# A change to a kernel

A Trainium2 kernel in Tile. Each change is traced through the code before it is run; then its result is given, and at the end why.

## The inputs

From the reference program:

~~~python
D_MODEL = 1024
BATCH = 1
SEQ = 256
DEPTH = 2
N_MIXERS = 2
N_META = 16
D_FF = 2816
CONV_WIDTH = 3
HEAD_DIM = 64
V_DIM = 2 * HEAD_DIM
N_HEADS = D_MODEL // (2 * HEAD_DIM)
ROT_DIM = HEAD_DIM // 4
ROPE_THETA = 500000.0
Q_BLOCK = 128
FRONT_PAD = Q_BLOCK - N_META
N_CONV_LAYERS = (DEPTH + N_MIXERS - 1) // N_MIXERS
N_ATTN_LAYERS = DEPTH // N_MIXERS
NORM_EPS = 1e-6
SUBLN_EPS = 1e-5
NEG_INF = -1e30
DEPTH_2 = 1
HEAD_DIM_2 = 128
DSA_HEADS = 4
MOBA_HEADS = 4
IDX_HEADS = 8
IDX_DIM = 64
DSA_TOPK_MAX = 256
MOBA_BLOCK = 256
MOBA_TOPK = 3
D_FF_2 = -(-8 * D_MODEL // 768) * 256
ROPE_THETA_2 = 10000.0
EPS = 1e-6
NEG = -1e30
DSA_Q_BLOCK = 128
MOBA_Q_BLOCK = 32
DSA_W = DSA_HEADS * HEAD_DIM_2
MOBA_W = MOBA_HEADS * HEAD_DIM_2
IN_SIZES = (DSA_W, DSA_W, DSA_W, IDX_HEADS * IDX_DIM, IDX_DIM, IDX_HEADS,
            MOBA_W, MOBA_W, MOBA_W, D_MODEL, D_MODEL)
IN_W = sum(IN_SIZES)
N_MOD = 6
_drawn_inputs = setup_inputs
def setup_inputs(seed=0):
    out = dict(first_inputs(seed))
    for name, value in second_inputs(seed + 1).items():
        if name != "x":
            out[name + "_2"] = value
    return out
def setup_inputs(seed=0):
    import zlib
    import numpy as np
    out = dict(_drawn_inputs(seed))
    spreads = {}
    factors = {'attn_subln_g': 4.648,
     'ln_ffn2': 3.121,
     'b_mod_2': 3.16,
     'g_mix_norm_2': 8.0,
     'g_ffn_norm_2': 6.875,
     'g_q_dsa_2': 8.0,
     'g_k_dsa_2': 8.0,
     'g_q_moba_2': 8.0,
     'g_k_moba_2': 8.0}
    for name, (base, spread) in spreads.items():
        noise = np.random.default_rng([zlib.crc32(name.encode()), seed]).standard_normal(out[name].shape)
        drawn = base * np.exp(spread * noise) if base else spread * noise
        out[name] = __import__('jax').numpy.asarray(drawn.astype(out[name].dtype))
    for name, factor in factors.items():
        out[name] = (out[name] * factor).astype(out[name].dtype)
    return out
~~~

## The kernel

This version passes the check below. Parts that the changes do not touch are left out, as marked.

~~~python
import math
from contextlib import ExitStack
import numpy as np
import concourse.bass as bass
import concourse.tile as tile
from concourse import mybir
from concourse._compat import with_exitstack
F32 = mybir.dt.float32
F32R = mybir.dt.float32r
BF = mybir.dt.bfloat16
AF = mybir.ActivationFunctionType
ALU = mybir.AluOpType
AX = mybir.AxisListType
D = 1024
DT = D // 128
SEQ = 256
META = 16
TOK = SEQ + META
# ... lines 19 to 21 left out
EPS = 1e-6
# ... lines 23 to 39 left out
def a_order(kind):
    ncols, kts, first = A_STAGES[kind]
# ... lines 42 to 51 left out
def a_depth(kind, c):
    kts = A_STAGES[kind][1]
    return kts[c % len(kts)]
A_STAGES = {
    "gu": (2 * FT, (DT,), 4),
    "down": (DT, (FT,), 1),
    "conv_in": (3 * DT, (DT,), 4),
    "conv_out": (DT, (DT,), 2),
# ... lines 60 to 72 stand in the diff
    if kind == "b2":
        return B_UNITS + 1
    return len(a_order(kind)) // 16
STD_UNITS = sum(stage_units(k) for k, _ in SEQUENCE) - 1
@with_exitstack
def block_kernel(ctx, tc, a, out):
    nc = tc.nc
    V, S, G, P = nc.vector, nc.scalar, nc.gpsimd, nc.tensor
    const = ctx.enter_context(tc.tile_pool(name="const", bufs=1))
    wp = ctx.enter_context(tc.tile_pool(name="wp", bufs=LOOK + 1))
    big = ctx.enter_context(tc.tile_pool(name="big", bufs=1))
    sc = ctx.enter_context(tc.tile_pool(name="sc", bufs=2))
    sm = ctx.enter_context(tc.tile_pool(name="sm", bufs=4))
    pp = ctx.enter_context(tc.tile_pool(name="pp", bufs=8, space=bass.MemoryType.PSUM))
    ctx.enter_context(tc.manual_schedule())
    def bank(name="bank"):
        return pp.tile([128, 512], F32, tag="ps", name=name)
    cols = const.tile([128, NCOLS], F32, name="cols")
    ident = const.tile([128, 128], F32, name="ident")
    identb = const.tile([128, 128], BF, name="identb")
    ones = const.tile([128, 1], F32, name="ones")
    half = const.tile([128, 4], F32, name="half")
    tri = const.tile([128, 128], F32, name="tri")
    trib = const.tile([128, 128], BF, name="trib")
    h = const.tile([128, DT, TOK], F32, name="h")
    warm = const.tile([128, 256], F32R, name="warm")
# ... lines 99 to 104 stand in the diff
    nc.sync.dma_start(cols, a["cols"])
    loads = []
    stage_base = []
    u = 0
    std = 0
    nmod = 0
# ... lines 111 to 117 stand in the diff
                std += 1
            u += 1
            if kind == "down" and i in (0, 1, 2, 4, 5, 6) and nmod < 24:
                loads.append(("m", nmod, nmod))
                nmod += 1
    raws = {}
    st = {"dma": 0, "use": 0, "part": 0, "slot": 0, "lo": None}
    whi, wlo = {}, {}
    macc = {}
    csil = const.tile([128, DT], F32, name="csil")
    def push_dma(to=None):
        while st["dma"] < len(loads) and st["dma"] < st["use"] + RAW:
            i = st["dma"]
            kind, _, src = loads[i]
            r = wp.tile([128, 2048], F32, tag="raw", name="raw", bufs=RAW)
# ... lines 133 to 146 left out
    def later(d, fn):
        seq[0] += 1
        pending.append((st["slot"] + d, seq[0], fn))
    def mod_finish(j):
        acc = macc.pop(j)
        def go():
            p = bank("pmod")
            for i in range(2):
                P.transpose(p[:, i * 128:(i + 1) * 128], acc[:, 0, i * 128:(i + 1) * 128], ident)
            for i in range(2):
                S.activation(p[:, i * 128:(i + 1) * 128], p[:, i * 128:(i + 1) * 128], AF.Copy,
                             accum_out=modT[:, 2 * j + i:2 * j + i + 1])
            G.tensor_tensor(modT[:, 2 * j:2 * j + 2], modT[:, 2 * j:2 * j + 2], col("bmod", 2 * j, 2), op=ALU.add)
# ... lines 160 to 170 left out
    def split_part(limit):
# ... lines 172 to 174 left out
        kind, uu, _ = loads[st["use"]]
# ... lines 176 to 179 left out
        if kind == "m":
            if part == 0:
                macc[uu] = sc.tile([128, 2, 256], F32, tag="macc", name="macc")
# ... lines 183 to 196 left out
        if part == 0:
            whi[uu] = wp.tile([128, 2048], F32R, tag="whi", name="whi")
            wlo[uu] = wp.tile([128, 2048], F32R, tag="wlo", name="wlo")
        s = slice(part * n // np_, (part + 1) * n // np_)
        hi, lo = whi[uu], wlo[uu]
# ... lines 202 to 204 left out
        def go():
            V.tensor_tensor(lo[:, s], r[:, s], hi[:, s], op=ALU.subtract)
            if last:
                advance()
# ... lines 209 to 215 left out
    def slot(quiet=False):
        st["slot"] += 1
        g = st["slot"]
        due = sorted(p for p in pending if p[0] <= g)
        for p in due:
            pending.remove(p)
            p[2]()
        if quiet or g % 4:
            return
        uu, off = divmod(g, 16)
        nxt = loads[st["use"]] if st["use"] < len(loads) else None
        if off in (4, 12):
            if not (nxt and nxt[0] == "m"):
                split_part(uu + LOOK)
        elif nxt and (nxt[0] == "m" or nxt[1] < uu + LOOK):
            split_part(uu + LOOK)
    def flush():
        while pending:
            pending.sort()
            pending.pop(0)[2]()
    def ready(uu):
        while st["use"] < len(loads) and (loads[st["use"]][0] == "m" or loads[st["use"]][1] <= uu):
            if loads[st["use"]][0] == "m" and uu in whi:
                break
            split_part(uu)
    def mm3(p, wh, wl, xh, xl, first, last):
        P.matmul(p, lhsT=wh, rhs=xh, start=first, stop=False)
        P.matmul(p, lhsT=wh, rhs=xl, start=False, stop=False)
        P.matmul(p, lhsT=wl, rhs=xh, start=False, stop=last)
    def stage_a(si, xh, xl, n_of, done, tail=None):
        kind, _ = SEQUENCE[si]
        order = a_order(kind)
        base = stage_base[si]
        ps = {}
        late = []
        for i, (c, k) in enumerate(order):
            kt = a_depth(kind, c)
            uu, j = base + i // 16, i % 16
# ... lines 254 to 276 left out
    OFFS = {TOK: ((0, 0, 16), (16, 16, 128), (144, 144, 128)), SEQ: ((0, 0, 128), (128, 128, 128))}
    def keep_warm(n):
        p = bank("pwarm")
        for _ in range(n):
            P.matmul(p[:, 0:256], lhsT=warm[:, 0:128], rhs=warm, start=True, stop=True)
    def col_sums(p, t, T, first, last):
        for j, (o, _, _) in enumerate(OFFS[T]):
            P.matmul(p[:, j:j + 1], lhsT=t[:, o:o + 128], rhs=ones, start=first and j == 0,
                     stop=last and j == len(OFFS[T]) - 1, skip_group_check=True)
    def stat_fin(p, T, scale, eps):
        n = len(OFFS[T])
        v = sm.tile([128, 4], F32, tag="stv", name="stv")
        V.tensor_scalar(v[:, :n], p[:, :n], scale, eps, op0=ALU.mult, op1=ALU.add)
        r = sm.tile([128, 4], F32, tag="str", name="str")
        G.tensor_tensor(r[:, :n], v[:, :n], half[:, :n], op=ALU.pow)
        return r
    def stat_cols(parts, T, scale, eps):
        p = bank("pst")
        for i, t in enumerate(parts):
            col_sums(p, t, T, i == 0, i == len(parts) - 1)
        return stat_fin(p, T, scale, eps)
    def stat_bcast(r, T):
        p = bank("pbc")
        for j, (_, d, _) in enumerate(OFFS[T]):
            P.transpose(p[:, d:d + 128], r[:, j:j + 1].to_broadcast([128, 128]), ident)
        return p
    def split_xk(xh, xl, hv, k, gname):
        S.activation(xh[:, k], hv[:, k], AF.Copy, scale=col(gname, k))
        V.scalar_tensor_tensor(xl[:, k], hv[:, k], col(gname, k), xh[:, k], op0=ALU.mult, op1=ALU.subtract)
    def square_into(acc, hv, k, T, eng):
        if k == 0:
            S.activation(acc[:, :T], hv[:, 0], AF.Square)
        else:
            q = sc.tile([128, TOK], F32, tag="sq", name="sq", bufs=3)
            S.activation(q[:, :T], hv[:, k], AF.Square)
# ... lines 312 to 317 stand in the diff
        X = {}
        def done(c, p):
            if c == 0:
                S.activation(acc[:, :T], p[:, :T], AF.Square)
            else:
                q = sc.tile([128, TOK], F32, tag="sq", name="sq", bufs=3)
                S.activation(q[:, :T], p[:, :T], AF.Square)
                if c == DT - 1:
                    X["q"] = q
                    V.tensor_scalar(fg[:, c], p[:, :T], pcol(c), None, op0=ALU.mult)
                    return
                later(2, lambda: V.tensor_tensor(acc[:, :T], acc[:, :T], q[:, :T], op=ALU.add))
            S.activation(fg[:, c], p[:, :T], AF.Copy, scale=pcol(c))
# ... lines 331 to 337 stand in the diff
            keep_warm(9)
            r = stat_fin(X["p"], T, 1.0 / D, EPS)
            pb = stat_bcast(r, T)
            keep_warm(12)
# ... lines 342 to 394 stand in the diff
            S.activation(b[:, :T], p[:, :T], AF.Copy)
            R["b"] = b
            if need_r2:
# ... lines 398 to 404 stand in the diff
        return lambda c, k, xh, xl: (xh[:, k], xl[:, k], T)
    def split_out(dh, dl, z, scale=None):
        if scale is None:
            S.activation(dh, z, AF.Copy)
            V.tensor_tensor(dl, z, dh, op=ALU.subtract)
# ... lines 410 to 421 stand in the diff
            if c % 2 == 0:
                keep[m] = p
                return
# ... lines 425 to 445 stand in the diff
    G.memset(ones, 1.0)
    wz = sc.tile([128, 256], F32, tag="gs", name="wz")
    G.memset(wz, 0.0)
    V.tensor_copy(warm, wz)
    S.activation(csil, col("c", 0, DT), AF.Silu)
    nc.gpsimd.dma_start(ident, a["ident"])
    nc.gpsimd.dma_start(tri, a["tri"])
    xh = big.tile([128, DT, TOK], F32R, tag="xh", name="xh")
    xl = big.tile([128, DT, TOK], F32R, tag="xl", name="xl")
    for k in range(DT):
        split_xk(xh, xl, h, k, "f100")
# ... lines 457 to 459 left out
    for k in range(DT):
        square_into(a0, h, k, TOK, G)
        if k % 2:
            split_part(1)
    R = deferred(a0, TOK)
    G.tensor_copy(identb, ident)
    G.tensor_copy(trib, tri)
    for l in range(2):
        for i, p_ in enumerate(("f1", "mx", "f2")):
            G.tensor_scalar(post[:, l, i], col(f"{p_}{l}1", 0, DT), 1.0 if p_ == "mx" else 0.5, None, op0=ALU.mult)
    def pcol(l, i):
# ... lines 471 to 477 stand in the diff
    zh, zl = z2[:, 0], z2[:, 1]
    keep = {}
    def conv_done(c, p):
        m = c // 3
# ... lines 482 to 485 left out
        t = sc.tile([128, TOK], F32, tag="gs", name="cv")
        uu_ = sc.tile([128, TOK], F32, tag="us", name="uu")
        y = sc.tile([128, TOK], F32, tag="sg", name="yy")
        b = sc.tile([128, TOK], F32, tag="pn", name="bb", bufs=3)
        V.tensor_tensor(t, pc_[:, :TOK], R["b2"], op=ALU.mult)
        V.tensor_tensor(uu_, px_[:, :TOK], t, op=ALU.mult)
        S.activation(y, uu_, AF.Copy, scale=col("cw2", m))
        V.tensor_tensor(b, pb_[:, :TOK], R["b"], op=ALU.mult)
        later(2, lambda: conv2(m, y, uu_, b))
    def conv2(m, y, uu_, b):
        V.scalar_tensor_tensor(y[:, 1:], uu_[:, :TOK - 1], col("cw1", m), y[:, 1:], op0=ALU.mult, op1=ALU.add)
        V.scalar_tensor_tensor(y[:, 2:], uu_[:, :TOK - 2], col("cw0", m), y[:, 2:], op0=ALU.mult, op1=ALU.add)
        V.tensor_tensor(y, b, y, op=ALU.mult)
        S.activation(zh[:, m], y, AF.Copy)
        later(2, lambda: V.tensor_tensor(zl[:, m], y, zh[:, m], op=ALU.subtract))
    stage_a(2, xh, xl, plain(TOK), conv_done)
# ... lines 502 to 514 stand in the diff
    tabs = mx.tile([128, 6, TOK], F32, name="tabs")
    rot, rr = tabs[:, 0:2], tabs[:, 2:6]
    nc.gpsimd.dma_start(rot, a["rot"])
# ... lines 518 to 522 left out
    def attn_consts():
        t = at2.tile([128, 64], F32, tag="l64", name="l64")
        l2 = sm.tile([128, 4], F32, tag="l2", name="l2")
# ... lines 526 to 530 left out
        V.tensor_tensor(l2[:, 0:1], l2[:, 3:4], l2[:, 2:3], op=ALU.subtract)
        V.tensor_scalar(lamc, l2[:, 0:1], -LAMBDA_INIT, None, op0=ALU.add)
        V.tensor_scalar(subg, col("sub"), 1.0 - LAMBDA_INIT, None, op0=ALU.mult)
# ... lines 534 to 538 left out
    def head(hd):
        X = {}
# ... lines 541 to 554 left out
            vr = sc.tile([128, TOK], F32, tag="gs", name="vr")
# ... lines 556 to 571 left out
        def s_sc(c):
# ... lines 573 to 575 left out
            if c == 0:
                X["mx"] = sm.tile([128, 4], F32, tag="mx", name="mx")
                X["sum"] = sm.tile([128, 4], F32, tag="sum", name="sum")
                X["e"] = at2.tile([128, 2, 144 + 272], F32, tag="ee", name="ee")
# ... lines 580 to 607 left out
        def s_pv():
# ... lines 609 to 615 left out
            q = sc.tile([128, TOK], F32, tag="sq", name="sq", bufs=3)
# ... lines 617 to 624 left out
            for j in range(2):
                S.activation(o[:, j * 128:(j + 1) * 128], p[:, j * 128:(j + 1) * 128], AF.Copy,
                             scale=r[:, j:j + 1])
# ... lines 628 to 633 left out
        def got(i, p):
            later(1, lambda: (s_q, s_k, s_v)[i](p))
            if i == 2:
                when = (6, 10, 12, 20, 32, 39, 47) if hd < HEADS - 1 else (5, 7, 9, 15, 23, 29, 37)
                for d, f in zip(when, (s_vt, lambda: s_sc(0), lambda: s_sc(1), s_a, s_at, s_pv, s_ot)):
                    later(d, f)
        return got
    heads = {}
    def qkv_done(c, p):
        hd, i = divmod(c, 3)
# ... lines 644 to 646 left out
    def qkv_n(c, k, xh_, xl_):
        if c % 3 == 0:
            return xh_[:, k, META:], xl_[:, k, META:], SEQ
        return xh_[:, k], xl_[:, k], TOK
    stage_a(8, xh, xl, qkv_n, qkv_done)
    hx = h[:, :, META:]
# ... lines 653 to 692 stand in the diff
    at2 = sp.enter_context(tc.tile_pool(name="b2s", bufs=2))
    pre = mx.tile([128, 10, 128], F32, tag="bra", name="pre")
    rot2 = pre[:, 0:4].rearrange("p (f c) d -> p f c d", f=2)
    grow = pre[:, 4:8]
    roti = pre[:, 8:10].rearrange("p f (c d) -> p f c d", c=2)
    kiT = mx.tile([128, SEQ], F32, name="kiT")
    wi = mx.tile([128, 2, 8], F32, name="wi")
# ... lines 700 to 714 stand in the diff
    oh, ol = o2[:, 0], o2[:, 1]
    def idx_rope(dst, src, nh, c):
        n = nh * 64
        ck = roti[:, 0, c][:, None, :].to_broadcast([128, nh, 64])
        t = sc.tile([128, 256], F32, tag="gs", name="it")
# ... lines 720 to 722 left out
        t2 = sc.tile([128, 256], F32, tag="us", name="it2")
        d4 = t2[:, :n].rearrange("p (h f d) -> p h f d", f=2, d=32)
        for f in range(2):
            sk = roti[:, 1, c, 32 * f:32 * f + 32][:, None, :].to_broadcast([128, nh, 32])
            V.tensor_tensor(d4[:, :, f], s4[:, :, 1 - f], sk, op=ALU.mult)
        V.tensor_tensor(dst, t[:, :n], t2[:, :n], op=ALU.add)
    def qi_done(uq, c, p):
        t = at2.tile([128, 256], F32, tag="os", name="qr")
        idx_rope(t, p[:, 0:256], 4, c)
        def tr():
            q = bank("pqi")
            for j in range(2):
                P.transpose(q[:, j * 128:(j + 1) * 128], t[:, j * 128:(j + 1) * 128], ident)
# ... lines 736 to 751 stand in the diff
        V.tensor_scalar(wi[:, c], p[:, 64:72], IDX_SCALE, None, op0=ALU.mult)
        G.tensor_copy(t[:, 1], t[:, 0])
        def tr():
            q = bank("pki")
# ... lines 756 to 762 stand in the diff
        acc = sc.tile([128, TOK], F32, tag=("rb", "rb2")[c], name="iacc", bufs=1)
        accs[c] = acc
        def pair(j):
            for b in range(2):
                p = bank("pix")
                P.matmul(p[:, 0:n], lhsT=qiT[64 * b:64 * b + 64, j, c * 128:(c + 1) * 128],
                         rhs=kiT[64 * b:64 * b + 64, 0:n], start=True, stop=True)
                r = sc.tile([128, TOK], F32, tag="sq", name="ir", bufs=3)
                S.activation(r[:, :n], p[:, :n], AF.Relu)
                w = wi[:, c, 2 * j + b:2 * j + b + 1]
                if j == 0 and b == 0:
                    V.tensor_scalar(acc[:, :n], r[:, :n], w, None, op0=ALU.mult)
                else:
                    V.scalar_tensor_tensor(acc[:, :n], r[:, :n], w, acc[:, :n], op0=ALU.mult, op1=ALU.add)
        for j in range(4):
            later(1 + 3 * j + c, lambda j=j: pair(j))
        later(14 + 3 * c, lambda: topk(c))
    def topk(c):
        n = 128 * (c + 1)
        acc = accs.pop(c)
# ... lines 783 to 794 left out
            t = sc.tile([128, TOK], F32, tag="sq", name="tm", bufs=3)
# ... lines 796 to 802 left out
    def qk_done(gi, dst, c, p):
        q = sc.tile([128, TOK], F32, tag="sq", name="sq", bufs=3)
# ... lines 805 to 811 left out
        def ro():
            t = sc.tile([128, 256], F32, tag="gs", name="qn")
# ... lines 814 to 816 left out
            t2 = sc.tile([128, 256], F32, tag="us", name="qt2")
# ... lines 818 to 826 left out
            def tr():
# ... lines 828 to 834 left out
    def b_head(hd, q, k, v, dsa):
        X = {}
# ... lines 837 to 853 left out
        def s_n():
            e = X["e"]
            r = sm.tile([128, 2], F32, tag="rcp", name="rc2")
            V.reciprocal(r, X["su"])
            for c, s in ((0, slice(0, 128)), (1, slice(128, 384))):
                V.tensor_scalar(e[:, s], e[:, s], r[:, c:c + 1], None, op0=ALU.mult)
        def s_t():
            p = bank("pbt")
            for j in range(3):
                P.transpose(p[:, j * 128:(j + 1) * 128], X["e"][:, j * 128:(j + 1) * 128], ident)
            t = at2.tile([128, 384], F32, tag="ee", name="et2")
            S.activation(t, p[:, 0:384], AF.Copy)
            X["t"] = t
        def s_pv():
            p = bank("pbo")
            P.matmul(p[:, 0:256], lhsT=v[:, 0], rhs=X["t"][:, 0:256], start=True, stop=False)
            P.matmul(p[:, 128:256], lhsT=v[:, 1], rhs=X["t"][:, 256:384], start=False, stop=True)
            split_out(oh[:, hd], ol[:, hd], p[:, 0:256])
        return s_sc, s_n, s_t, s_pv
# ... lines 873 to 886 stand in the diff
                key = (n[0], bu)
                if c == 0:
                    XT[key] = at2.tile([128, 2, SEQ], F32, tag=n[0] + "T", name=n[0] + "T")
                qk_done(2 * br + (n[0] == "k"), XT[key], c, p)
            else:
                if c == 0:
                    XT["v", bu] = at2.tile([128, 2, 2, 128], F32, tag="vT", name="vT")
                v = XT["v", bu]
                S.activation(v[:, :, c], p[:, 0:256].rearrange("p (h d) -> p h d", h=2), AF.Copy)
                if c == 1:
                    k_, q_ = XT["k", bu - 2], XT["q", bu - 1]
                    hp = (bu - 3) // 3
                    for i in range(2):
                        wait = 10 if br else 14
                        steps = b_head(2 * hp + i, q_[:, i], k_[:, i], v[:, i], br == 0)
# ... lines 902 to 1001 stand in the diff
    return w.reshape(k // 128, 128, n // 128, 128)
def _pack(kind, cols):
    t = np.stack([cols[c][k] for c, k in a_order(kind)])
    return np.ascontiguousarray(t.reshape(-1, 16, 128, 128).transpose(0, 2, 1, 3)).reshape(-1, 128, 2048)
def _col_list(w):
    t = _tiles(w)
    return [t[:, :, c, :] for c in range(t.shape[2])]
def _interleave(*ws):
    ls = [_col_list(w) for w in ws]
    return [l[i] for i in range(len(ls[0])) for l in ls]
# ... lines 1012 to 1017 left out
def _arrays(i):
    A = {}
    h = np.concatenate([i["meta_tokens"], i["x"][0]], axis=0)
# ... lines 1021 to 1038 left out
    co, si = _rope(TOK, 16, 500000.0)
# ... lines 1040 to 1047 left out
    def table(dim):
        c_, s_ = _rope(SEQ, dim, 10000.0)
# ... lines 1050 to 1057 left out
    seg = [w2[:, off[j]:off[j + 1]] for j in range(11)]
    A["wk"] = _b_unit(np.concatenate([seg[4], seg[5]], axis=1))
    def gu(w):
        return _pack("gu", _interleave(w[:, :DFF], w[:, DFF:]))
    def ffn(w1, w2_):
        return [gu(w1), _pack("down", _col_list(w2_))]
    cin = i["conv_w_in"][0]
    qkv = i["attn_w_qkv"][0]
    qi = seg[3].reshape(2, 4, 128, 2, 256).transpose(0, 2, 1, 3, 4).reshape(2, 128, 2048)
    bu = [qi]
    for q, k, v in ((0, 1, 2), (6, 7, 8)):
        for j in range(2):
            for s in (k, q, v):
                bu.append(_b_unit(seg[s][:, 256 * j:256 * (j + 1)])[None])
    W = []
    W += ffn(i["ffn1_w_gu"][0], i["ffn1_w_down"][0])
    W += [_pack("conv_in", _interleave(cin[:, :D], cin[:, D:2 * D], cin[:, 2 * D:]))]
    W += [_pack("conv_out", _col_list(i["conv_w_out"][0]))]
    W += ffn(i["ffn2_w_gu"][0], i["ffn2_w_down"][0])
    W += ffn(i["ffn1_w_gu"][1], i["ffn1_w_down"][1])
# ... lines 1078 to 1086 stand in the diff
    assert A["w"].shape[0] == STD_UNITS
    wm = i["w_mod_2"][0]
    A["wmod"] = np.ascontiguousarray(wm.reshape(DT, 128, 24, 256).transpose(2, 1, 0, 3)).reshape(24, 128, 2048)
    return A
def kernel(**inputs):
# ... lines 1092 to 1095 left out
    aps = {n[3:]: nc.dram_tensor(n, v.shape, mybir.dt.from_np(v.dtype), kind="ExternalInput").ap()
           for n, v in arrays.items()}
    out = nc.dram_tensor("out_dram", (DT, 128, SEQ), F32, kind="ExternalOutput").ap()
# ... lines 1099 to 1102 left out
    return np.ascontiguousarray(got.reshape(D, SEQ).T).reshape(1, SEQ, D)
~~~

## The check

Each version is built for the chip and then run in the instruction-level simulator with its race detector on. The run must end, and the outputs must be finite and agree with the reference within bounds. A version can fail by a data race, a semaphore race, a deadlock, NaN or inf, wrong values, a read of memory that it has not written, or a refusal by the build. The simulator fills memory that was never written with NaN and refuses most reads of bytes that still belong to an earlier tile. Tile gives a tile its slot at its first write; tiles of one tag take their slots in the order in which the code first writes them, while other ready work may be reordered; a deadlock over slots is found when the kernel is built.

## Change 1, to the kernel above

~~~diff
--- before.py
+++ after.py
@@ -60,13 +60,14 @@
     "qkv": (3 * DT, (DT,), 4),
     "o": (DT, (DT,), 6),
     "bra": (DT, (4,), 1),
-    "merge": (3 * DT, (DT, DT, 4), 1),
+    "gpre": (4, (DT,), 4),
+    "merge": (2 + 3 * (DT - 2), (4, 4) + (DT, DT, 4) * (DT - 2), 1),
     "out2": (DT, (DT,), 2),
 }
 SEQUENCE = [
     ("gu", "f1_0"), ("down", "f1_0"), ("conv_in", "cin"), ("conv_out", "cout"), ("gu", "f2_0"), ("down", "f2_0"),
     ("gu", "f1_1"), ("down", "f1_1"), ("qkv", "qkv"), ("o", "o"), ("gu", "f2_1"), ("down", "f2_1"),
-    ("b2", "in2"), ("bra", "bra"), ("merge", "merge"), ("out2", "out2"), ("gu", "ff_2"), ("down", "ff_2"),
+    ("gpre", "gpre"), ("b2", "in2"), ("bra", "bra"), ("merge", "merge"), ("out2", "out2"), ("gu", "ff_2"), ("down", "ff_2"),
 ]
 B_UNITS = 14
 def stage_units(kind):
@@ -99,6 +100,8 @@
     modT = const.tile([128, 48], F32, name="modT")
     lamc = const.tile([128, 1], F32, name="lamc")
     post = const.tile([128, 2, 3, DT], F32, name="post")
+    def gain(name):
+        return lambda k: col(name, k)
     def col(name, j=0, n=1):
         o = COLS[name][0]
         return cols[:, o + j:o + j + n]
@@ -111,7 +114,7 @@
     for kind, _ in SEQUENCE:
         stage_base.append(u)
         for i in range(stage_units(kind)):
-            if kind == "b2" and i == 2:
+            if kind == "b2" and i == 0:
                 loads.append(("k", u, 0))
             else:
                 loads.append(("w", u, std))
@@ -312,6 +315,15 @@
             eng.tensor_tensor(acc[:, :T], acc[:, :T], q[:, :T], op=ALU.add)
     def new_acc():
         return sc.tile([128, TOK], F32, tag="acc", name="acc")
+    def new_x(T, shift=None):
+        n = T + (2 if shift is not None else 0)
+        xh = big.tile([128, DT, n], F32R, tag="xh", name="xh")
+        xl = big.tile([128, DT, n], F32R, tag="xl", name="xl")
+        if shift is not None:
+            sb = shift[:, :, None].to_broadcast([128, DT, 2])
+            S.activation(xh[:, :, T:n], sb, AF.Copy)
+            V.tensor_tensor(xl[:, :, T:n], sb, xh[:, :, T:n], op=ALU.subtract)
+        return xh, xl
     def postnorm_evac(T, pcol):
         fg = big.tile([128, DT, T], F32, tag="fg", name="fg")
         acc = new_acc()
@@ -331,7 +343,7 @@
         def tail():
             X["p"] = bank("pst")
             col_sums(X["p"], acc, T, True, False)
-        def finish(hv, gname, need_r2=False):
+        def finish(hv, gcol, need_r2=False, shift=None):
             flush()
             keep_warm(4)
             col_sums(X["p"], X["q"], T, False, True)
@@ -342,53 +354,40 @@
             rs = sc.tile([128, TOK], F32, tag="rs", name="rs", bufs=1)
             V.tensor_tensor(fg[:, 0], fg[:, 0], pb[:, :T], op=ALU.mult)
             S.activation(rs[:, :T], pb[:, :T], AF.Copy)
-            xh = big.tile([128, DT, T], F32R, tag="xh", name="xh") if gname else None
-            xl = big.tile([128, DT, T], F32R, tag="xl", name="xl") if gname else None
+            xh, xl = new_x(T, shift)
             nd = 3
             for k in range(nd, DT):
                 G.tensor_tensor(fg[:, k], fg[:, k], rs[:, :T], op=ALU.mult)
             a2 = new_acc()
-            def hi(k):
-                if gname:
-                    S.activation(xh[:, k], hv[:, k], AF.Copy, scale=col(gname, k))
             def lo(k):
-                if gname:
-                    V.scalar_tensor_tensor(xl[:, k], hv[:, k], col(gname, k), xh[:, k], op0=ALU.mult,
-                                           op1=ALU.subtract)
-            def square(k):
-                if gname:
-                    square_into(a2, hv, k, T, G)
-                else:
-                    if k < 5:
-                        square_into(a2, hv, k, T, V)
-                        return
-                    if k == 5:
-                        col_sums(X["p2"], a2, T, True, False)
-                    q = sc.tile([128, TOK], F32, tag="sq", name="sq", bufs=3)
-                    S.activation(q[:, :T], hv[:, k], AF.Square)
-                    col_sums(X["p2"], q, T, False, k == DT - 1)
-            if not gname:
-                X["p2"] = bank("pst")
+                V.scalar_tensor_tensor(xl[:, k, :T], hv[:, k], gcol(k), xh[:, k, :T], op0=ALU.mult, op1=ALU.subtract)
             for k in range(DT):
                 if 0 < k < nd:
                     V.tensor_tensor(fg[:, k], fg[:, k], rs[:, :T], op=ALU.mult)
                 V.tensor_tensor(hv[:, k], hv[:, k], fg[:, k], op=ALU.add)
-                hi(k)
+                S.activation(xh[:, k, :T], hv[:, k], AF.Copy, scale=gcol(k))
                 if k >= 1:
                     lo(k - 1)
                     if k >= 2:
-                        square(k - 2)
+                        square_into(a2, hv, k - 2, T, G)
             lo(DT - 1)
-            square(DT - 2)
-            square(DT - 1)
-            if not gname:
-                return X["p2"]
+            square_into(a2, hv, DT - 2, T, G)
+            square_into(a2, hv, DT - 1, T, G)
             return xh, xl, deferred(a2, T, need_r2)
         return done, tail, finish
     def deferred(acc, T, need_r2=False):
         R = {}
         def go():
-            R["col"] = stat_cols([acc], T, 1.0 / D, EPS)
+            p = bank("pst")
+            n = len(OFFS[T])
+            v = sm.tile([128, 4], F32, tag="stv", name="stv")
+            for j, (o, _, _) in enumerate(OFFS[T]):
+                P.transpose(p[:, j * 128:(j + 1) * 128], acc[:, o:o + 128], ident)
+            V.tensor_reduce(v[:, :n], p[:, :n * 128].rearrange("p (j f) -> p j f", j=n), axis=AX.X, op=ALU.add)
+            G.tensor_scalar(v[:, :n], v[:, :n], 1.0 / D, EPS, op0=ALU.mult, op1=ALU.add)
+            r = sm.tile([128, 4], F32, tag="str", name="str")
+            G.tensor_tensor(r[:, :n], v[:, :n], half[:, :n], op=ALU.pow)
+            R["col"] = r
         def go2():
             p = stat_bcast(R["col"], T)
             b = sc.tile([128, TOK], F32, tag="rb", name="rb", bufs=1)
@@ -398,7 +397,7 @@
                 b2 = sc.tile([128, TOK], F32, tag="rb2", name="rb2", bufs=1)
                 V.tensor_tensor(b2[:, :T], b[:, :T], b[:, :T], op=ALU.mult)
                 R["b2"] = b2
-        later(24, go)
+        later(23, go)
         later(29, go2)
         return R
     def plain(T):
@@ -410,12 +409,12 @@
         else:
             S.activation(dh, z, AF.Copy, scale=scale)
             V.scalar_tensor_tensor(dl, z, scale, dh, op0=ALU.mult, op1=ALU.subtract)
-    def ffn(si, xh, xl, T, R, done2, tail2=None):
+    def ffn(si, xh, xl, T, R, done2, tail2=None, shift=False):
         with tc.tile_pool(name="ffn", bufs=1) as fp:
             ah = fp.tile([128, FT, TOK], F32R, name="ah")
             al = fp.tile([128, FT, TOK], F32R, name="al")
-            ffn_body(si, xh, xl, T, R, done2, tail2, ah, al)
-    def ffn_body(si, xh, xl, T, R, done2, tail2, ah, al):
+            ffn_body(si, xh, xl, T, R, done2, tail2, shift, ah, al)
+    def ffn_body(si, xh, xl, T, R, done2, tail2, shift, ah, al):
         keep = {}
         def done(c, p):
             m = c // 2
@@ -425,21 +424,27 @@
             pg, pu = keep.pop(m), p
             s = sc.tile([128, TOK], F32, tag="sg", name="sg")
             u_ = sc.tile([128, TOK], F32, tag="us", name="us")
-            if R is not None:
-                g_ = sc.tile([128, TOK], F32, tag="gs", name="gs")
-                V.tensor_tensor(g_[:, :T], pg[:, :T], R["b"][:, :T], op=ALU.mult)
+            g_ = sc.tile([128, TOK], F32, tag="gs", name="gs")
+            V.tensor_tensor(g_[:, :T], pg[:, :T], R["b"][:, :T], op=ALU.mult)
+            if shift:
+                b = sm.tile([128, 2], F32, tag="bias", name="bias")
+                V.tensor_copy(b[:, 0:1], pg[:, T:T + 1])
+                V.tensor_copy(b[:, 1:2], pu[:, T:T + 1])
+                S.activation(s[:, :T], g_[:, :T], AF.Silu, bias=b[:, 0:1])
+            else:
                 S.activation(s[:, :T], g_[:, :T], AF.Silu)
-                V.tensor_tensor(u_[:, :T], pu[:, :T], R["b"][:, :T], op=ALU.mult)
-            else:
-                S.activation(s[:, :T], pg[:, :T], AF.Silu)
+            V.tensor_tensor(u_[:, :T], pu[:, :T], R["b"][:, :T], op=ALU.mult)
             def e1():
-                V.tensor_tensor(u_[:, :T], s[:, :T], u_[:, :T] if R is not None else pu[:, :T], op=ALU.mult)
+                if shift:
+                    V.scalar_tensor_tensor(u_[:, :T], u_[:, :T], b[:, 1:2], s[:, :T], op0=ALU.add, op1=ALU.mult)
+                else:
+                    V.tensor_tensor(u_[:, :T], s[:, :T], u_[:, :T], op=ALU.mult)
                 S.activation(ah[:, m, :T], u_[:, :T], AF.Copy)
             def e2():
                 V.tensor_tensor(al[:, m, :T], u_[:, :T], ah[:, m, :T], op=ALU.subtract)
             later(2, e1)
             later(5, e2)
-        stage_a(si, xh, xl, plain(T), done)
+        stage_a(si, xh, xl, plain(T + (2 if shift else 0)), done)
         stage_a(si + 1, ah, al, lambda c, k, xh_, xl_: (xh_[:, k, :T], xl_[:, k, :T], T), done2, tail2)
     push_dma()
     G.memset(half, -0.5)
@@ -471,7 +476,7 @@
         return lambda c: post[:, l, i, c:c + 1]
     done, tail, finish = postnorm_evac(TOK, pcol(0, 0))
     ffn(0, xh, xl, TOK, R, done, tail)
-    xh, xl, R = finish(h, "mx00", need_r2=True)
+    xh, xl, R = finish(h, gain("mx00"), need_r2=True)
     mp = ctx.enter_context(ExitStack())
     mx = mp.enter_context(tc.tile_pool(name="conv", bufs=1))
     z2 = mx.tile([128, 2, DT, TOK], F32R, name="z2")
@@ -502,13 +507,13 @@
     done, tail, finish = postnorm_evac(TOK, pcol(0, 1))
     stage_a(3, zh, zl, plain(TOK), done, tail)
     mp.close()
-    xh, xl, R = finish(h, "f200")
+    xh, xl, R = finish(h, gain("f200"))
     done, tail, finish = postnorm_evac(TOK, pcol(0, 2))
     ffn(4, xh, xl, TOK, R, done, tail)
-    xh, xl, R = finish(h, "f110")
+    xh, xl, R = finish(h, gain("f110"))
     done, tail, finish = postnorm_evac(TOK, pcol(1, 0))
     ffn(6, xh, xl, TOK, R, done, tail)
-    xh, xl, R = finish(h, "mx10")
+    xh, xl, R = finish(h, gain("mx10"))
     mp = ctx.enter_context(ExitStack())
     mx = mp.enter_context(tc.tile_pool(name="attn", bufs=1))
     at2 = mp.enter_context(tc.tile_pool(name="attn2", bufs=2))
@@ -653,40 +658,38 @@
     done, tail, finish = postnorm_evac(SEQ, pcol(1, 1))
     stage_a(9, zh, zl, plain(SEQ), done, tail)
     mp.close()
-    xh, xl, R = finish(hx, "f210")
+    xh, xl, R = finish(hx, gain("f210"))
     done, tail, finish = postnorm_evac(SEQ, pcol(1, 2))
     ffn(10, xh, xl, SEQ, R, done, tail)
-    pst2 = finish(hx, None)
     def mod(i, k=0, n=1):
         return modT[:, 8 * i + k:8 * i + k + n]
     gsc = const.tile([128, 2, DT], F32, name="gsc")
     for i, (m, g) in enumerate(((1, "gm"), (4, "gf"))):
         V.scalar_tensor_tensor(gsc[:, i], mod(m, 0, DT), 1.0, col(g, 0, DT), op0=ALU.add, op1=ALU.mult)
-    def modnorm(i, pst):
-        keep_warm(9)
-        r = stat_fin(pst, SEQ, 1.0 / D, EPS)
-        pb = stat_bcast(r, SEQ)
-        keep_warm(12)
-        rs = sc.tile([128, TOK], F32, tag="rs", name="rs", bufs=1)
-        xh = big.tile([128, DT, SEQ], F32R, tag="xh", name="xh")
-        xl = big.tile([128, DT, SEQ], F32R, tag="xl", name="xl")
+    xh, xl, R = finish(hx, lambda k: gsc[:, 0, k:k + 1], shift=mod(0, 0, DT))
+    ga = [sc.tile([128, 2, SEQ], F32, tag="macc", name="ga") for _ in range(2)]
+    def gate_pre(c, p):
+        def go():
+            b = sm.tile([128, 2], F32, tag="bias", name="bias")
+            V.tensor_scalar(b[:, 0:1], p[:, SEQ:SEQ + 1], 0.5, None, op0=ALU.mult)
+            t = ga[c // 2][:, c % 2]
+            V.tensor_tensor(t, p[:, :SEQ], R["b"][:, :SEQ], op=ALU.mult)
+            S.activation(t, t, AF.Tanh, bias=b[:, 0:1], scale=0.5)
+        later(1, go)
+    stage_a(12, xh, xl, plain(SEQ + 2), gate_pre)
+    def normed():
         t = big.tile([128, DT, SEQ], F32, tag="fg", name="xn")
-        V.tensor_tensor(t[:, 0], hx[:, 0], pb[:, :SEQ], op=ALU.mult)
-        S.activation(rs[:, :SEQ], pb[:, :SEQ], AF.Copy)
-        for k in range(3, DT):
-            G.tensor_tensor(t[:, k], hx[:, k], rs[:, :SEQ], op=ALU.mult)
         def lo(k):
-            V.tensor_tensor(xl[:, k], t[:, k], xh[:, k], op=ALU.subtract)
+            V.tensor_tensor(xl[:, k, :SEQ], t[:, k], xh[:, k, :SEQ], op=ALU.subtract)
         for k in range(DT):
-            if 0 < k < 3:
-                V.tensor_tensor(t[:, k], hx[:, k], rs[:, :SEQ], op=ALU.mult)
-            V.tensor_scalar(t[:, k], t[:, k], gsc[:, i, k:k + 1], mod(3 * i, k), op0=ALU.mult, op1=ALU.add)
-            S.activation(xh[:, k], t[:, k], AF.Copy)
+            eng = V if k < 4 else G
+            eng.tensor_tensor(t[:, k], hx[:, k], R["b"][:, :SEQ], op=ALU.mult)
+        for k in range(DT):
+            V.tensor_scalar(t[:, k], t[:, k], gsc[:, 0, k:k + 1], mod(0, k), op0=ALU.mult, op1=ALU.add)
+            S.activation(xh[:, k, :SEQ], t[:, k], AF.Copy)
             if k:
                 lo(k - 1)
         lo(DT - 1)
-        return xh, xl
-    xh, xl = modnorm(0, pst2)
     mp = ctx.enter_context(ExitStack())
     mx = mp.enter_context(tc.tile_pool(name="b2", bufs=1))
     sp = ctx.enter_context(ExitStack())
@@ -700,15 +703,6 @@
     nc.gpsimd.dma_start(rot2, a["rot2"])
     nc.gpsimd.dma_start(roti, a["roti"])
     nc.gpsimd.dma_start(grow, a["grow"])
-    rg = big.tile([128, 4, 2, 2, 128], F32, tag="fg", name="rg")
-    for i in range(4):
-        if i in (0, 2):
-            G.tensor_scalar(grow[:, i], grow[:, i], 128 ** -0.5, None, op0=ALU.mult)
-        G.tensor_tensor(rg[:, i, 0], rot2[:, 0], grow[:, i][:, None, :].to_broadcast([128, 2, 128]), op=ALU.mult)
-        for hf in range(2):
-            o = slice(64 * hf, 64 * hf + 64)
-            G.tensor_tensor(rg[:, i, 1, :, o], rot2[:, 1, :, o],
-                            grow[:, i, 64 * (1 - hf):64 * (2 - hf)][:, None, :].to_broadcast([128, 2, 64]), op=ALU.mult)
     qiT = mx.tile([128, 4, SEQ], F32, name="qiT")
     msk = mx.tile([128, 2, 256], BF, name="msk")
     o2 = mx.tile([128, 2, 8, SEQ], F32R, name="o2")
@@ -736,16 +730,22 @@
             S.activation(qiT[:, 2 * uq:2 * uq + 2, c * 128:(c + 1) * 128],
                          q[:, 0:256].rearrange("p (j t) -> p j t", j=2), AF.Copy)
         later(9, tr)
+        if uq == 1 and c == 1:
+            for c_ in range(2):
+                later(13 + 6 * c_, lambda c_=c_: idx_scores(c_))
     def ki_done(p):
         r = sc.tile([128, TOK], F32, tag="gs", name="kw")
-        S.activation(r[:72, :SEQ], p[:72, :SEQ], AF.Copy)
+        b = sm.tile([128, 2], F32, tag="bias", name="bias")
+        V.tensor_copy(b[:72, 0:1], p[:72, SEQ:SEQ + 1])
+        V.tensor_tensor(r[:72, :SEQ], p[:72, :SEQ], R["b"][:72, :SEQ], op=ALU.mult)
+        V.tensor_scalar(r[:72, :SEQ], r[:72, :SEQ], b[:72, 0:1], None, op0=ALU.add)
         def tr():
             q = bank("pkw")
             for c in range(2):
                 P.transpose(q[:, c * 128:c * 128 + 72], r[:72, c * 128:(c + 1) * 128], ident[:72, :72])
             for c in range(2):
                 ki_rope(c, q[:, c * 128:c * 128 + 72])
-        later(3, tr)
+        later(5, tr)
     def ki_rope(c, p):
         t = sc.tile([128, 2, 64], F32, tag="pn", name="kr", bufs=3)
         idx_rope(t[:, 0], p[:, 0:64], 1, c)
@@ -756,7 +756,6 @@
             P.transpose(q[:, 0:128], t.rearrange("p a d -> p (a d)"), ident)
             S.activation(kiT[:, c * 128:(c + 1) * 128], q[:, 0:128], AF.Copy)
         later(6, tr)
-        later(12 + 6 * c, lambda: idx_scores(c))
     accs = {}
     def idx_scores(c):
         n = 128 * (c + 1)
@@ -873,14 +872,14 @@
     def run_head(d, steps):
         for off, f in zip((0, 6, 11, 16), steps):
             later(d + off, f)
-    base = stage_base[12]
-    BU = ["qi", "qi", "ki"] + [n + str(i) for b in "ab" for i in range(2) for n in ("k", "q", "v")]
+    base = stage_base[13]
+    BU = ["ki", "qi", "qi"] + [n + str(i) for b in "ab" for i in range(2) for n in ("k", "q", "v")]
     assert len(BU) == B_UNITS + 1
     XT = {}
     def b_done(bu, c, p):
         n = BU[bu]
         if n == "qi":
-            qi_done(bu, c, p)
+            qi_done(bu - 1, c, p)
         else:
             br = 0 if bu < 9 else 1
             if n[0] in "kq":
@@ -902,100 +901,121 @@
                         run_head(wait + 6 * i, steps)
     for bu in range(B_UNITS + 1):
         uu = base + bu
+        if bu == 2:
+            continue
+        ready(uu)
+        if bu == 0:
+            p = bank("pki")
+            n = SEQ + 2
+            for k in range(DT):
+                mm3(p[:72, :n], whi[uu][:, 72 * k:72 * k + 72], wlo[uu][:, 72 * k:72 * k + 72], xh[:, k], xl[:, k],
+                    k == 0, k == DT - 1)
+                if k == DT - 1:
+                    ki_done(p)
+                slot()
+                slot()
+            normed()
+            rg = big.tile([128, 4, 2, 2, 128], F32, tag="fg", name="rg")
+            for i in range(4):
+                if i in (0, 2):
+                    G.tensor_scalar(grow[:, i], grow[:, i], 128 ** -0.5, None, op0=ALU.mult)
+                G.tensor_tensor(rg[:, i, 0], rot2[:, 0], grow[:, i][:, None, :].to_broadcast([128, 2, 128]), op=ALU.mult)
+                for hf in range(2):
+                    o = slice(64 * hf, 64 * hf + 64)
+                    G.tensor_tensor(rg[:, i, 1, :, o], rot2[:, 1, :, o],
+                                    grow[:, i, 64 * (1 - hf):64 * (2 - hf)][:, None, :].to_broadcast([128, 2, 64]), op=ALU.mult)
+            continue
         if bu == 1:
-            continue
-        if bu == 0:
             ps = {(b, c): bank("bcol") for b in range(2) for c in range(2)}
             for k in range(DT):
                 if k % 4 == 0:
                     ready(uu + k // 4)
                 wu = uu + k // 4
+                for half_ in range(2):
+                    for b in range(2):
+                        s = slice(((k % 4) * 2 + b) * 256, ((k % 4) * 2 + b + 1) * 256)
+                        for c in range(2):
+                            t = slice(c * 128, (c + 1) * 128)
+                            p = ps[b, c][:, 0:256]
+                            if half_ == 0:
+                                P.matmul(p, lhsT=xh[:, k, t], rhs=whi[wu][:, s], start=k == 0, stop=False)
+                                P.matmul(p, lhsT=xh[:, k, t], rhs=wlo[wu][:, s], start=False, stop=False)
+                            else:
+                                P.matmul(p, lhsT=xl[:, k, t], rhs=whi[wu][:, s], start=False, stop=k == DT - 1)
                 for b in range(2):
-                    s = slice(((k % 4) * 2 + b) * 256, ((k % 4) * 2 + b + 1) * 256)
                     for c in range(2):
-                        t = slice(c * 128, (c + 1) * 128)
-                        p = ps[b, c][:, 0:256]
-                        P.matmul(p, lhsT=xh[:, k, t], rhs=whi[wu][:, s], start=k == 0, stop=False)
-                        P.matmul(p, lhsT=xh[:, k, t], rhs=wlo[wu][:, s], start=False, stop=False)
-                        P.matmul(p, lhsT=xl[:, k, t], rhs=whi[wu][:, s], start=False, stop=k == DT - 1)
                         if k == DT - 1:
-                            b_done(b, c, ps[b, c])
+                            b_done(1 + b, c, ps[b, c])
                         slot()
             continue
-        ready(uu)
-        if bu == 2:
-            p = bank("pki")
-            for k in range(DT):
-                mm3(p[:72, :SEQ], whi[uu][:, 72 * k:72 * k + 72], wlo[uu][:, 72 * k:72 * k + 72], xh[:, k], xl[:, k],
-                    k == 0, k == DT - 1)
-                if k == DT - 1:
-                    ki_done(p)
-                slot()
-                slot()
-            continue
-        w = 256
         for c in range(2):
             t = slice(c * 128, (c + 1) * 128)
             p = bank("bcol")
             for k in range(DT):
-                s = slice(k * w, (k + 1) * w)
-                P.matmul(p[:, :w], lhsT=xh[:, k, t], rhs=whi[uu][:, s], start=k == 0, stop=False)
-                P.matmul(p[:, :w], lhsT=xh[:, k, t], rhs=wlo[uu][:, s], start=False, stop=False)
-                P.matmul(p[:, :w], lhsT=xl[:, k, t], rhs=whi[uu][:, s], start=False, stop=k == DT - 1)
+                s = slice(k * 256, (k + 1) * 256)
+                P.matmul(p[:, :256], lhsT=xh[:, k, t], rhs=whi[uu][:, s], start=k == 0, stop=False)
+                P.matmul(p[:, :256], lhsT=xh[:, k, t], rhs=wlo[uu][:, s], start=False, stop=False)
+                P.matmul(p[:, :256], lhsT=xl[:, k, t], rhs=whi[uu][:, s], start=False, stop=k == DT - 1)
                 if k == DT - 1:
                     b_done(bu, c, p)
                 slot()
     bra = mx.tile([128, DT, SEQ], F32, tag="bra", name="bra")
     def bra_done(c, p):
         S.activation(bra[:, c], p[:, :SEQ], AF.Copy)
-    stage_a(13, oh, ol, plain(SEQ), bra_done)
+    stage_a(14, oh, ol, plain(SEQ), bra_done)
     flush()
     sp.close()
     mg = mp.enter_context(tc.tile_pool(name="merge", bufs=1))
     mh = mg.tile([128, DT, SEQ], F32R, name="mh")
     ml = mg.tile([128, DT, SEQ], F32R, name="ml")
     keep3 = {}
+    def merge_col(c):
+        return (c, 2) if c < 2 else (2 + (c - 2) // 3, (c - 2) % 3)
     def merge_done(c, p):
-        j, i = divmod(c, 3)
+        j, i = merge_col(c)
+        if c < 2:
+            keep3[0], keep3[1] = ga[j][:, 0], ga[j][:, 1]
+            V.scalar_tensor_tensor(keep3[0], keep3[0], 1.0, bra[:, j], op0=ALU.add, op1=ALU.mult)
         if i < 2:
-            t = sc.tile([128, TOK], F32, tag=("gs", "us")[i], name="bt")
-            S.activation(t[:, :SEQ], p[:, :SEQ], AF.Tanh, scale=0.5)
+            t = sc.tile([128, TOK], F32, tag=("gs", "us")[i], name="bt")[:, :SEQ]
+            S.activation(t, p[:, :SEQ], AF.Tanh, scale=0.5)
             keep3[i] = t
             if i == 0:
-                V.scalar_tensor_tensor(t[:, :SEQ], t[:, :SEQ], 1.0, bra[:, j], op0=ALU.add, op1=ALU.mult)
+                V.scalar_tensor_tensor(t, t, 1.0, bra[:, j], op0=ALU.add, op1=ALU.mult)
             return
         t0, t1 = keep3.pop(0), keep3.pop(1)
-        V.scalar_tensor_tensor(t1[:, :SEQ], t1[:, :SEQ], 1.0, p[:, :SEQ], op0=ALU.add, op1=ALU.mult)
-        V.tensor_tensor(t1[:, :SEQ], t1[:, :SEQ], t0[:, :SEQ], op=ALU.add)
-        split_out(mh[:, j], ml[:, j], t1[:, :SEQ], scale=0.5)
+        V.scalar_tensor_tensor(t1, t1, 1.0, p[:, :SEQ], op0=ALU.add, op1=ALU.mult)
+        V.tensor_tensor(t1, t1, t0, op=ALU.add)
+        split_out(mh[:, j], ml[:, j], t1, scale=0.5)
     def merge_n(c, k, xh_, xl_):
-        if c % 3 == 2:
+        if merge_col(c)[1] == 2:
             return oh[:, 4 + k], ol[:, 4 + k], SEQ
-        return xh_[:, k], xl_[:, k], SEQ
-    stage_a(14, xh, xl, merge_n, merge_done)
+        return xh_[:, k, :SEQ], xl_[:, k, :SEQ], SEQ
+    stage_a(15, xh, xl, merge_n, merge_done)
     acc2 = new_acc()
-    Y = {}
+    xh, xl = new_x(SEQ, mod(3, 0, DT))
     def out2_done(c, p):
         V.scalar_tensor_tensor(hx[:, c], p[:, :SEQ], mod(2, c), hx[:, c], op0=ALU.mult, op1=ALU.add)
+        def e1():
+            S.activation(xh[:, c, :SEQ], hx[:, c], AF.Copy, scale=gsc[:, 1, c:c + 1])
+            square_into(acc2, hx, c, SEQ, G)
+        def e2():
+            V.scalar_tensor_tensor(xl[:, c, :SEQ], hx[:, c], gsc[:, 1, c:c + 1], xh[:, c, :SEQ], op0=ALU.mult,
+                                   op1=ALU.subtract)
         if c < DT - 1:
-            later(1, lambda: square_into(acc2, hx, c, SEQ, G))
+            later(1, e1)
+            later(3, e2)
         else:
-            Y["q"] = sc.tile([128, TOK], F32, tag="sq", name="sq", bufs=3)
-            S.activation(Y["q"][:, :SEQ], hx[:, c], AF.Square)
-    def out2_tail():
-        Y["p"] = bank("pst")
-        col_sums(Y["p"], acc2, SEQ, True, False)
-    stage_a(15, mh, ml, plain(SEQ), out2_done, out2_tail)
+            e1()
+            e2()
+    stage_a(16, mh, ml, plain(SEQ), out2_done)
     mp.close()
-    flush()
-    keep_warm(4)
-    col_sums(Y["p"], Y["q"], SEQ, False, True)
-    xh, xl = modnorm(1, Y["p"])
+    R = deferred(acc2, SEQ)
     def fin(c, p):
         o = sc.tile([128, TOK], F32, tag="pn", name="fo", bufs=3)
         V.scalar_tensor_tensor(o[:, :SEQ], p[:, :SEQ], mod(5, c), hx[:, c], op0=ALU.mult, op1=ALU.add)
         nc.sync.dma_start(out[c], o[:, :SEQ])
-    ffn(16, xh, xl, SEQ, None, fin)
+    ffn(17, xh, xl, SEQ, R, fin, shift=True)
     flush()
 def _tiles(w):
     k, n = w.shape
@@ -1078,9 +1098,11 @@
     W += [_pack("qkv", _interleave(qkv[:, :D], qkv[:, D:2 * D], qkv[:, 2 * D:]))]
     W += [_pack("o", _col_list(i["attn_w_o"][0]))]
     W += ffn(i["ffn2_w_gu"][1], i["ffn2_w_down"][1])
+    ga, gb, wb = seg[9], seg[10], i["w_br_moba_2"][0]
+    W += [_pack("gpre", _interleave(ga[:, :256], gb[:, :256]))]
     W += bu
     W += [_pack("bra", _col_list(i["w_br_dsa_2"][0]))]
-    W += [_pack("merge", _interleave(seg[9], seg[10], i["w_br_moba_2"][0]))]
+    W += [_pack("merge", _col_list(wb[:, :256]) + _interleave(ga[:, 256:], gb[:, 256:], wb[:, 256:]))]
     W += [_pack("out2", _col_list(i["w_out_2"][0]))]
     W += ffn(i["w_gate_up_2"][0], i["w_down_2"][0])
     A["w"] = np.concatenate(W, axis=0)
~~~

### Trace

**Step 1. The hunks in order.**
1. `A_STAGES`/`SEQUENCE`: new `gpre`; `merge` now has 20 columns; later stage numbers rise by one.
2. `gain` helper.
3. The `"k"` load moves to b2 unit 0.
4. `new_x`: tags `xh`/`xl`, optionally two extra columns.
5. `finish`: gain callback, `shift`; the no-gain branch is gone.
6. `deferred`: three or two transposes plus `tensor_reduce` in bank `pst`; `go` at +23.
7. `ffn`: bias from column T; tag `bias` in `sm`.
8. Callers use `gain`; `modnorm` is replaced by `finish(..., shift)`, `gate_pre` and `normed`; `ga` uses tag `macc`.
9. `rg` (tag `fg`) is built later.
10. `qi_done`/`ki_done`: `idx_scores` launched elsewhere, bias for ki.
11. The b2 loop order is ki, qi, qi; the matmul order of qi changes.
12. `merge_col`, `merge_done`, `out2_done`, `R = deferred(acc2, SEQ)`, stages 14 to 17.
13. Host packing.

**Step 2. Unit counts.** `gpre` has 4*8 = 32 items, 2 units. `merge` has 2*4 + 6*(8+8+4) = 128 items, 8 units; before it was 160 items, 10 units. The sum is unchanged, and `assert A["w"].shape[0] == STD_UNITS` holds with both packs (4 and 20 columns). Stage numbers: gpre 12, b2 13, bra 14, merge 15, out2 16, gu 17. They match `stage_base[13]` and the calls. The kts tuple has 2 + 18 = 20 entries, so `c % len(kts)` gives 4, 4, 8, 8, 4 and so on, as `merge_col` expects: c=2 gives (2,0), c=10 gives (4,2), c=19 gives (7,2).

**Step 3. Is modT complete when `gsc` reads it, now before the flush in `finish`?** `mod(4,0,DT)` is columns 32..39, written by j = 16..19. Six mod loads go with each of the first four down stages, so j = 18, 19 sit behind units 0 and 1 of stage 11. To reach the weights of unit 2, `ready` must walk past both. Then more than eight units of 16 slots remain for the delayed `mod_finish`. Its exact delay is left out, but the margin exceeds 100 slots. `mod(0)` comes from the first down stage; mod(5), j = 20..23, is read only at the end. No stale read shows.

**Step 4. The widened x tiles.** n = 258; the slot is sized by the 272-column tiles, so `big` does not grow. `shift[:, :, None].to_broadcast([128, DT, 2])` matches `xh[:, :, 256:258]`. Both engines' operands are SBUF. Every reader of column 256 (`plain(SEQ + 2)`, ki with `n = SEQ + 2`, the gu of ffn 17) reads after `new_x` wrote it. The product fits a bank, 258 of 512 fp32. `plain` returns the whole 258-wide row where T is 258, and ki's `mm3` takes it too; elsewhere `:SEQ` or token slices are used.

**Step 5. `deferred`.** For TOK the transposes read 0:128, 16:144 and 144:272 of `acc`, filling 384 columns; the reduce over the feature axis gives v[token, j], the layout that `col_sums` gave. VectorE reads one PSUM input; GpSimd touches only `v`, `half` and `r` in SBUF. The transposes overwrite disjoint columns and nothing else accumulates in that bank.

**Step 6. Does `gate_pre` find `R["b"]`?** Let the stage start at slot g0. `go` runs at g0+23, `go2` at g0+29. The body of `a_order` is left out; the `first` of 4 equals gu's. With four columns interleaved over k, c=0 completes at item 28, its callback is registered at g0+28 and is due at g0+29. `due` is sorted by (slot, seq), and `go2` has the lower seq, so it runs first. The gu stage needs `R["b"]` directly at item 29, consistent with that. The last gate callback falls at g0+32, before or at the start of b2, still ahead of `normed`.

**Step 7. Arithmetic.** x before normalization is hx·gsc, so p·r + shift·W equals the normed product. Tanh takes 0.5·(p·r) + 0.5·p[:,256], matching 0.5 of the old argument. ffn: Silu(g·r+b) and (u·r + b1)·s. ki: multiply by `R["b"][:72]`, then add the bias over the same 72 rows it copied. All agree with `modnorm`, whose shift was mod(0) and mod(3), gains gsc 0 and 1.

**Step 8. `macc` slots.** `ga` takes both slots at its first writes, in stage 12. All mod loads precede stage 12's weights, and `finish` flushes pending `mod_finish` calls. No macc tile follows. `ga[j]` holds gate a in 0, gate b in 1: packed columns are a0, b0, a1, b1, hence c//2 and c%2. `merge_done` for c=0,1 picks these, sets i=2 and pops both.

**Step 9. b2 weights.** bu=0 reads `whi[base]`, 576 columns of the `"k"` load now at i==0; 16 slots. bu=1 reads base+1 for k<4 and base+2 from k=4, where `ready(uu + 1)` is called; bu=2 is skipped; 32 slots. Slots stay aligned with units. For k=3 all twelve matmuls precede the four slots, so no later read of base+1 follows a reuse. Each bank starts at k=0 in half 0 and stops at k=7 in half 1; four separate banks, so no start clears another group.

**Step 10. `normed` and `rg`.** `normed` overwrites `xh[:, k, :SEQ]` after ki's last matmul in program order; Tile orders the write after the read. `xn` and then `rg` share tag `fg`, in that order, and `qk_done` first uses `rg` at bu=3. `ki_done` and `normed` are the last readers of tag `rb`; `iacc` first takes it about 13 slots after the last `qi_done`. The kw tile (`gs`, two slots) is read five slots later, before any other `gs` tile.

**Step 11. Can the `os` tiles lock?** Four `qi_done` calls come one slot apart at s..s+3, and two slots exist; `tr` runs at +9. The third `idx_rope` on VectorE waits for the transpose at s+9. Between them TensorE issues bu=3 matmuls for k up to about 5. Are their weights split earlier on VectorE? Lookahead prepares unit base+3 ahead of s; the value of `LOOK` is left out, but this unit's place after qi is what ki's unit had. Banks: four qi banks, one for bu=3 and one for `pqi` make six of eight. bu=3's `b_done` comes at s+11, behind the first transpose. No cycle forms on the printed lines.

**Step 12. idx timing.** kiT is written around slot 14+5+6 = 25 of b2, the last qiT at about 47+9, and `idx_scores(0)` at about 60, with the first pair at 61. The previous launch was at about 61, so `msk` reaches the heads no later.

**Step 13. Out2 and the end.** e1 for c=0 writes `acc2` before any add; e2 reads xh[:, c] after e1. The last column does both at once, and `deferred` reads `acc2` 23 slots later. `new_x` reallocates tag `xh` after the merge matmuls that read the old tile. `mp.close()` without a flush leaves nothing pending that touches mx or mg: an e2 at +3 for c=6 has run before c=7 ends. `bias` tiles, four slots, live about two slots each. `sm` grows by a few small slots.

**Step 14. Weighing.** No fault was followed to its end. The riskiest new access is `R["b"]` in `gate_pre`, closed by `later(1, go)` with the (slot, seq) sort; next is the `os` wait across bu=3. What remains uncertain lies in left-out lines: `LOOK`, the stage loop and the SBUF total. The forecast is that the version passes.

Verdict before the run: it passes the check (chance of passing: 81 in 100).

### Result

The version passed the check.

## Why change 1 passed

A near version read memory that it had not written, or went out of bounds:

~~~text
RuntimeError: Attempt to read data for sbuf tensor qiT_12757 (id: 1208) accessed memory that's potentially conflicting with
  - z3_8478 (line 526, id: 765)
  - ah_10243 (line 414, id: 987)
~~~

From that version to this one:

~~~diff
--- before.py
+++ after.py
@@ -731,4 +731,7 @@
                          q[:, 0:256].rearrange("p (j t) -> p j t", j=2), AF.Copy)
         later(9, tr)
+        if uq == 1 and c == 1:
+            for c_ in range(2):
+                later(13 + 6 * c_, lambda c_=c_: idx_scores(c_))
     def ki_done(p):
         r = sc.tile([128, TOK], F32, tag="gs", name="kw")
@@ -754,5 +757,4 @@
             S.activation(kiT[:, c * 128:(c + 1) * 128], q[:, 0:128], AF.Copy)
         later(6, tr)
-        later(12 + 6 * c, lambda: idx_scores(c))
     accs = {}
     def idx_scores(c):
~~~

`idx_scores` reads both `qiT` and `kiT`. Before the change, ki came after qi, so a launch from `ki_rope` was late enough. The new `BU` puts ki first, and here the launch hangs on qi instead.

Count slots from the start of b2. `ki_done` runs at 14, its `tr` at 19, and `kiT` is written at 25. The four `qi_done` calls fall at 44 to 47, so `qiT` is written at 53 to 56. The line that keeps this right is `if uq == 1 and c == 1:` with `later(13 + 6 * c_, ...)`. It launches at 60 and 66, and the first pairs run at 61 and 68, after every write.

The near version kept `later(12 + 6 * c, lambda: idx_scores(c))` in `ki_rope`. That launches at 31, and pair 0 issues its matmul at 32, some 21 slots before the first `qiT` write. Tile orders a read only after writes that the code has already issued, so the read took bytes last held by `z3` and `ah`. The message names exactly `qiT`, `z3` and `ah`. The deciding rule, that a read must be issued after its tile's write, shows in the code's order and in the message.

The trace in hindsight. Step 12 decided it: `kiT` at 25, last `qiT` at 47+9 = 56, launch at 60, first pair at 61. The recount agrees. 

The last step ranked `R["b"]` in `gate_pre` as the riskiest access and left out the `qiT` order, which is where the near version broke.

Step 6 rests on the left-out body of `a_order` and on the stage loop. Step 11 rests on `LOOK` and on a place taken over from the earlier order. Step 13's claim about c=6 and c=7 also rests on the stage loop. The pass settles the doubts over the `os` tiles, the SBUF total and `R["b"]`. It settles nothing of a run on the chip, where none is shown.

To carry over. When producers are reordered and a delayed consumer is launched from one of them, recount the slot of each operand's write against the consumer's first read, and check that the launch hangs on the producer that now finishes last or is delayed past that producer's write.
